# A change to a kernel

A Trainium2 kernel in Tile. Each change is traced through the code before it is run; then its result is given, and at the end why.

## The inputs

From the reference program:

~~~python
D_MODEL = 2048
BATCH = 1
SEQ = 512
DEPTH = 2
HEAD_DIM = 128
H_FOX = 6
H_DSA = 6
H_MEM = 4
D_FOX = H_FOX * HEAD_DIM
D_DSA = H_DSA * HEAD_DIM
D_MEMG = H_MEM * HEAD_DIM
D_MIX = D_FOX + D_DSA + D_MEMG
IDX_HEADS = 16
IDX_DIM = 64
INDEX_TOPK = 256
N_MEM = 256
Q_BLOCK = 128
ROPE_THETA = 10000.0
LN_EPS = 1e-5
ALPHA = (2 * DEPTH) ** 0.25
BETA = (8 * DEPTH) ** -0.25
NEG = -1e30
SPLITS = (
    D_FOX, D_FOX, D_FOX, D_FOX, H_FOX,
    D_DSA, D_DSA, D_DSA, D_DSA,
    IDX_HEADS * IDX_DIM, IDX_DIM, IDX_HEADS,
    D_MEMG, D_MEMG,
)
N_IN = sum(SPLITS)
kernel_name = "hybrid_fox_dsa_memory_deepnorm"
_drawn_inputs = setup_inputs
def setup_inputs(seed: int = 0) -> dict:
    key = jax.random.key(seed)
    ks = jax.random.split(key, 8)
    x = jax.random.normal(ks[0], (BATCH, SEQ, D_MODEL), jnp.float32)
    mem = jax.random.normal(ks[1], (BATCH, N_MEM, D_MODEL), jnp.float32)
    w_in = jax.random.normal(ks[2], (DEPTH, D_MODEL, N_IN), jnp.float32) * D_MODEL ** -0.5
    b_forget = 3.0 + 0.5 * jax.random.normal(ks[3], (DEPTH, H_FOX), jnp.float32)
    w_mem_kv = jax.random.normal(ks[4], (DEPTH, D_MODEL, 2 * D_MEMG), jnp.float32) * D_MODEL ** -0.5
    w_out = jax.random.normal(ks[5], (DEPTH, D_MIX, D_MODEL), jnp.float32) * (D_MIX ** -0.5) * BETA
    ln_gain = 1.0 + 0.05 * jax.random.normal(ks[6], (DEPTH, D_MODEL), jnp.float32)
    ln_bias = 0.02 * jax.random.normal(ks[7], (DEPTH, D_MODEL), jnp.float32)
    return {"x": x, "mem": mem, "w_in": w_in, "b_forget": b_forget, "w_mem_kv": w_mem_kv,
            "w_out": w_out, "ln_gain": ln_gain, "ln_bias": ln_bias}
def setup_inputs(seed=0):
    import zlib
    import numpy as np
    out = dict(_drawn_inputs(seed))
    spreads = {}
    factors = {'mem': 3.724, 'b_forget': 22.944, 'w_mem_kv': 3.653}
    for name, (base, spread) in spreads.items():
        noise = np.random.default_rng([zlib.crc32(name.encode()), seed]).standard_normal(out[name].shape)
        drawn = base * np.exp(spread * noise) if base else spread * noise
        out[name] = __import__('jax').numpy.asarray(drawn.astype(out[name].dtype))
    for name, factor in factors.items():
        out[name] = (out[name] * factor).astype(out[name].dtype)
    return out
~~~

## The kernel

This version passes the check below. Parts that the changes do not touch are left out, as marked.

~~~python
import math
import sys
from contextlib import ExitStack
import numpy as np
import concourse.bass as bass
import concourse.tile as tile
from concourse import mybir
from concourse._compat import with_exitstack
# ... lines 9 to 14 stand in the diff
P = 128
DM = 2048
SEQ = 512
NMEM = 256
DEPTH = 2
KT = DM // P
HD = 128
H_FOX, H_DSA, H_MEM = 6, 6, 4
NH = H_FOX + H_DSA + H_MEM
IDX_HEADS, IDX_DIM = 16, 64
TOPK = 128
# ... lines 26 to 30 left out
SCALE = HD ** -0.5
# ... lines 32 to 35 left out
FQ, FK, FV, FG, FL = 0, 768, 1536, 2304, 3072
DQ, DK, DV, DG = 3078, 3846, 4614, 5382
IQ, IK, IW, MQ, MG = 6150, 7174, 7238, 7254, 7766
# ... lines 39 to 42 left out
HEADS = (("f", 0), ("f", 1), ("d", 0), ("f", 4), ("d", 1), ("f", 2), ("f", 5), ("d", 2), ("f", 3),
# ... lines 44 to 49 left out
COUNTED = ("ck", "bt", "pr", "qh", "ql", "vraw", "tanh", "vh", "vl", "pthl", "y", "rope", "kmem", "vmem",
           "pm", "pth", "ptl", "yh", "yl")
def head_number(key):
    return key[1] + {"f": 0, "d": H_FOX, "m": H_FOX + H_DSA}[key[0]]
HEAD_GROUPS = tuple(tuple(head_number(k) for k in HEADS[i:i + 4]) for i in (0, 4, 8))
OUT_GROUPS = (*HEAD_GROUPS[:2], (12, 13, 14, 15), HEAD_GROUPS[2])
ORDER = [n for g in OUT_GROUPS for n in g]
PRODUCTS = {
    "P1": ("a", "A11", (0, 0), ((0, 0, 1), (0, 1, -1))),
    "P7": ("a", "S3", "T3", ((1, 1, -1),)),
    "Q4": ("a", "A22", "T4", ((1, 0, 1),)),
    "P2": ("b", "A12", (1, 0), ((0, 0, 1),)),
    "Q6": ("c", "S2", "T2", ((1, 0, -1),)),
    "Q5": ("c", "S1", "T1", ((1, 1, 1),)),
    "Q3": ("c", "S4", (1, 1), ((0, 1, 1),)),
}
# ... lines 66 to 72 stand in the diff
VAL_SECOND = (("Q5", 0), ("Q5", 1), ("Q3", 0), ("Q3", 1))
VAL_CHAIN = {"P1": "d", "P7": "a", "Q6": "a", "Q4": "a", "P2": "d", "Q5": "c", "Q3": "c"}
VAL_OPENS = ("P1", "P7", "Q5")
VAL_ENDS = ("Q4", "P2", "Q3")
GROWN = {"Q6": ("P7", (0, 0)), "Q4": ("Q6", (1, 0))}
PAIRED = {"T1": ((0, 0), (0, 1)), "T3": ((0, 1), (1, 1))}
def layer_chunks(l):
    out = [("small", l, 0, None)]
    for j in range(8):
        out.append(("iq", l, j, IQ + j * P))
    out += [("val", l, j, g) for j in range(2 * PAIRS) for g in range(4)]
    start = {"fq": FQ, "fk": FK, "dq": DQ, "dk": DK}
    out += [(c, l, h, start[c] + h * HD) for c, h in HEAD_CHUNKS]
# ... lines 86 to 89 left out
def all_chunks():
    out = []
    for l in range(DEPTH):
        out += [("mv", l, 0, g) for g in range(4)]
        out += [("mk", l, j, j * HD) for j in range(H_MEM)]
        out += layer_chunks(l)
    return out
def stream():
# ... lines 98 to 100 left out
    def product(kind, l, name, pair, gs=(0, 1)):
        right = PRODUCTS[name][2]
        for g in gs:
            at = lambda step: where[kind, l, 2 * pair + step[1], 2 * step[0] + g]
            if name in GROWN and (kind == "val" or name == "Q4"):
                of, step = GROWN[name]
                src = ("grown", (of, at(step)))
            elif kind == "val" and right in PAIRED and pair >= IN_DRAM:
                src = ("pair", tuple(at(step) for step in PAIRED[right]))
            elif isinstance(right, str):
                src = ("sum", (kind, l, right, pair, g))
            else:
                src = ("wall", at(right))
            out.append(({"val": "vs"}.get(kind, kind), l, (name, pair), g, src))
    for i, c in enumerate(wall):
        kind, l, j = c[:3]
        if kind == "out":
            if c == ("out", l, 0, 0):
                for name, pair in OUT_ORDER:
                    product("out", l, name, pair)
        elif kind == "val":
            if c == ("val", l, 0, 0):
                for order in (VAL_FIRST, VAL_SECOND):
                    for pair in range(PAIRS):
                        for name, g in order:
                            product("val", l, name, pair, (g,))
        else:
# ... lines 128 to 138 stand in the diff
    c[64:96] = np.tile(np.arange(IW, IW + 16), 2)
    c[96:128] = np.resize(np.arange(FL, FL + H_FOX), 32)
    return c
class Clock:
    def __init__(self):
        self.at = {"PE": 0.0, "ACT": 0.0, "DVE": 0.0, "POOL": 0.0}
        self.floor = 0.0
    def charge(self, eng, op, args, kw):
        if eng == "PE":
            n = args[0].shape[-1]
# ... lines 149 to 152 left out
            self.at["PE"] += took
# ... lines 154 to 156 left out
        else:
            some = [a for a in (*args[:2], kw.get("out")) if hasattr(a, "shape")]
            n = max(int(np.prod(a.shape[1:])) for a in some)
            if eng == "ACT":
                took = 0.00086 * n + (0.28 if kw.get("accum_out") is not None else 0.08)
                if not isinstance(kw.get("scale", 1.0), float):
                    took += 0.1
            elif eng == "DVE" and op == "tensor_scalar":
                took = 0.0007 * n + 0.07
            elif eng == "DVE":
# ... lines 167 to 171 left out
        self.at[eng] = max(self.at[eng], self.at["PE"], self.floor) + took
class Metered:
    def __init__(self, clock, eng, name):
        self.clock, self.eng, self.name = clock, eng, name
    def __getattr__(self, op):
        f = getattr(self.eng, op)
        def call(*args, **kw):
            self.clock.charge(self.name, op, args, kw)
            return f(*args, **kw)
        return call
class Engines:
    def __init__(self, nc, clock):
        self.sync = nc.sync
        self.tensor = Metered(clock, nc.tensor, "PE")
        self.vector = Metered(clock, nc.vector, "DVE")
        self.scalar = Metered(clock, nc.scalar, "ACT")
        self.gpsimd = Metered(clock, nc.gpsimd, "POOL")
# ... lines 189 to 202 left out
):
    clock = Clock()
    nc = Engines(tc.nc, clock)
    consts = ctx.enter_context(tc.tile_pool(name="consts", bufs=1))
# ... lines 207 to 211 left out
    dram = ctx.enter_context(tc.tile_pool(name="dram", bufs=1, space=bass.MemoryType.DRAM))
# ... lines 213 to 218 left out
    def slot(name, dt=F32, w=512):
        t = slots.tile([P, w], dt, tag="s", name=uid(name))
        if name in COUNTED:
            out_now.append(t)
        return t
# ... lines 224 to 228 left out
    def bank(name):
        return psum.tile([P, 512], F32, tag="b", name=uid(name))
# ... lines 231 to 234 left out
        clock.floor = clock.at["ACT"]
        split_lo(src, hi, lo)
        clock.floor = 0.0
    def split_hi(src, hi):
        nc.scalar.activation(hi, src, AF.Copy)
    def split_lo(src, hi, lo):
        nc.vector.tensor_tensor(lo, src, hi.bitcast(F32), op=ALU.subtract)
    def product(ps, a, b, start, stop, more=False):
        (ah, al), (bh, bl) = a, b
        nc.tensor.matmul(ps, ah, bh, start=start, stop=False, skip_group_check=more)
        nc.tensor.matmul(ps, ah, bl, start=False, stop=False, skip_group_check=more)
        nc.tensor.matmul(ps, al, bh, start=False, stop=stop, skip_group_check=more)
# ... lines 247 to 251 left out
    for i, (kind, l, j, g, (how, key)) in enumerate(chunks):
        if how == "grown":
            of = place[kind, l, (key[0], j[1]), g]
# ... lines 255 to 295 left out
    def grow_w(n):
        i, h = divmod(n, 2)
        if i in grows:
            to = grows[i]
# ... lines 300 to 308 left out
    def make_w(i, h):
        to = makes[i]
        of, lender = lends[to]
# ... lines 312 to 363 left out
    held = {i for pair in lends.values() for i in pair}
# ... lines 365 to 371 left out
        hi, lo = slot("memh", F32R), slot("meml", F32R)
# ... lines 373 to 379 left out
    def split_x(k):
        hi, lo = slot("xh", F32R), slot("xl", F32R)
        x = x_raw.pop(k)
# ... lines 383 to 391 left out
    ident = consts.tile([P, P], F32, name="ident")
    make_identity(tc.nc, ident)
    warm = psum.tile([P, 512], F32, tag="b", name="warm")
    for n in range(18):
        nc.tensor.transpose(warm[:, (n % 4) * P:(n % 4 + 1) * P], ident, ident)
    mhalf = consts.tile([P, 1], F32, name="mhalf")
    nc.gpsimd.memset(mhalf, -0.5)
    tabs = consts.tile([P, 2, SEQ], F32, name="tabs")
# ... lines 400 to 402 left out
    def load_tables():
        nc.sync.dma_start(bfc[96:96 + H_FOX, :], bf_in)
        nc.sync.dma_start(gcol.rearrange("p a b -> p (a b)"), gcol_in)
        nc.sync.dma_start(tabs.rearrange("p a b -> p (a b)"), tabs_in[:, :2 * SEQ])
    index_tabs = []
    def load_index_tables():
        for c in (2, 3):
            index_tabs.append(slot("tab"))
            nc.sync.dma_start(index_tabs[-1], tabs_in[:, c * SEQ:(c + 1) * SEQ])
# ... lines 412 to 415 left out
    def pool_waits():
        mark, seen = small("mark", 1), small("seen", 1)
        nc.vector.tensor_copy(mark, mhalf)
        nc.gpsimd.tensor_tensor(seen, mark, mhalf, op=ALU.mult)
    SUM_STEPS = {"T1": ((0, 0), (0, 1)), "T3": ((0, 1), (1, 1)), "T2": ("T1", (1, 1)),
                 "T4": ("T2", (1, 0))}
    def block(kind, l, pair, g, step):
        return wall[where[kind, l, 2 * pair + step[1], 2 * step[0] + g]]
    def add_weights(key, src):
        nc.gpsimd.dma_start(sums[key], src, accum_op=ALU.add, max_dma_last_dim=4 * DM)
    def weight_sums(kind, l, names, pairs, some=(0, 1)):
        for name in names:
            for n in some:
                step = SUM_STEPS[name][n]
                for pair in pairs:
                    for g in range(2):
                        key = (kind, l, name, pair, g)
                        if isinstance(step, str):
                            src = sums[kind, l, step, pair, g]
                        else:
                            src = block(kind, l, pair, g, step)
# ... lines 437 to 440 left out
                        else:
                            sums[key] = dram.tile([P, DM], F32, name=uid("sum"))
                            nc.gpsimd.dma_start(sums[key], src)
                        yield
    def paced(gen, steps=PACE):
        n = 0
        for _ in gen:
            n += 1
            while now[1] in ("kv", "second"):
                yield 1
            yield {"heads": 1, "out": 3, "index": 1 + n % 2}.get(now[1], steps)
    def value_sums(l):
        for name in ("T3", "T1"):
            for n in range(2):
                yield from weight_sums("val", l, (name,), range(IN_DRAM), (n,))
    def all_sums():
        for l in range(DEPTH):
            yield from paced(value_sums(l))
            yield from paced(weight_sums("out", l, ("T3", "T1", "T2"), range(2)))
# ... lines 460 to 466 stand in the diff
    active = []
    now = (0, "index")
    def begin(gen, wait=0, last=False, whole=False, but=None):
        active.append([wait, gen, last, whole, but])
    def tick(kind=None, half=False):
        for a in sorted(active, key=lambda a: a[2]):
            if half and a[3] or kind and a[4] == kind:
                continue
            if a[0] > 0:
                a[0] -= 1
# ... lines 477 to 481 left out
    def run_all():
        assert not flows
# ... lines 484 to 486 left out
    banks = {"held": 0, "main": 0}
    ahead = {"PE": 0.2, "ACT": 0.15, "DVE": 0.12, "POOL": 0.3}
    def flow(gen, age=None, due=1e9):
        f = [0.0, gen, None, 0, None, clock.at["PE"] if age is None else age, due]
# ... lines 491 to 493 left out
    def step_flow(f):
        eng = f[2]
        clock.floor = f[0]
        banks["held"] += f[3]
# ... lines 498 to 502 left out
        clock.floor = 0.0
        done = clock.at[eng] + ahead[eng] if eng else clock.at["PE"]
# ... lines 505 to 508 left out
    def free(n, eng):
        banks["held"] -= n
        freed.extend([clock.at[eng] + 0.1] * n)
    def fits(f, room):
        eng, t = f[2], clock.at["PE"]
        if f[4] is not None and not f[4]():
            return False
        if eng == "PE":
            return f[0] <= t and f[3] <= room
        return f[0] <= max(t, clock.at[eng]) and clock.at[eng] <= t + (SOON if now[1] == "heads" else LATER)
    def advance():
        while flows:
            t = clock.at["PE"]
            freed[:] = [x for x in freed if x > t]
            room = 8 - banks["main"] - banks["held"] - len(freed)
# ... lines 524 to 527 left out
    def drain(done):
        start = clock.at["PE"]
        while not done():
            advance()
            if not done():
                clock.at["PE"] += 0.2
            assert clock.at["PE"] < start + 100
    def finish_flow(f):
        f[6] = 0.0
        drain(lambda: f not in flows)
    gates, qs, ks = {}, {}, {}
    ys, left = {}, {}
# ... lines 540 to 553 stand in the diff
        kh, i, e = at // 8, at % 8 // 2, at % 2
        g = gates.pop(key)
        for t in range(2):
            if (kh, t, i) not in ys:
                ys[kh, t, i] = slot("y")
            c = slice(t * 256, (t + 1) * 256)
            nc.vector.scalar_tensor_tensor(ys[kh, t, i][:, e * 256:(e + 1) * 256], po[:, c], 0.5,
                                           g[:, c], op0=ALU.mult, op1=ALU.mult)
        free(1, "DVE")
        heads_done.append(n)
    def keep(*moves):
        for to, t in moves:
            nc.sync.dma_start(to, t.bitcast(F32))
        yield 1
    def keep_values(l, m, part, t):
        c = slice((2 * m + part) * HD, (2 * m + part + 1) * HD)
# ... lines 570 to 586 stand in the diff
        for qb in range(4):
            product(ps[qb // 2][:, (qb % 2) * 256:(qb % 2 + 1) * 256],
                    tuple(a[:, qb * P:(qb + 1) * P] for a in q), k2, True, True)
        yield "DVE",
        nm, sums, rec = small("nm", 4), small("sums", 4), small("rec", 4)
        for b in range(2):
            nc.vector.tensor_reduce(nm[:, 2 * b:2 * b + 2], ps[b].rearrange("p (a k) -> p a k", a=2),
                                    axis=AX.X, op=ALU.max, negate=True)
        nc.vector.tensor_scalar(nm, nm, SCALE, None, op0=ALU.mult)
        yield "ACT",
        pr = [slot("pm"), slot("pm")]
        for qb in range(4):
            cols = slice((qb % 2) * 256, (qb % 2 + 1) * 256)
            nc.scalar.activation(pr[qb // 2][:, cols], ps[qb // 2][:, cols], AF.Exp,
                                 bias=nm[:, qb:qb + 1], scale=SCALE, accum_out=sums[:, qb:qb + 1])
        free(2, "ACT")
# ... lines 603 to 609 stand in the diff
            cols = slice((qb % 2) * 256, (qb % 2 + 1) * 256)
            nc.vector.tensor_scalar(pr[qb // 2][:, cols], pr[qb // 2][:, cols], rec[:, qb:qb + 1],
                                    None, op0=ALU.mult)
        pt = []
        for m in range(2):
            yield "PE", 1
            tp = bank("ptm")
            for qb in range(4):
                c = (qb % 2) * 256 + m * P
                nc.tensor.transpose(tp[:, qb * P:(qb + 1) * P], pr[qb // 2][:, c:c + P], ident)
            hi, lo = slot("pth", F32R), slot("ptl", F32R)
            yield "ACT",
            split_hi(tp, hi)
            yield "DVE",
            split_lo(tp, hi, lo)
            free(1, "DVE")
            pt.append((hi, lo))
        del pr
        yield from gate(("m", j), ("mg", j), there)
        yield "PE", 1
        po = bank("po")
        for m in range(2):
            c = 2 * m * HD
# ... lines 633 to 657 stand in the diff
        cos_i, sin_i = index_tabs
        c = slice(first, SEQ)
        for a, b, n in QUARTERS[:rows // 32]:
            nc.scalar.activation(t2[a:a + n, c], ps[b:b + n, c], AF.Copy)
        nc.vector.tensor_tensor(t1[:rows, c], ps[:rows, c], cos_i[:rows, c], op=ALU.mult)
        nc.vector.tensor_tensor(t2[:rows, c], t2[:rows, c], sin_i[:rows, c], op=ALU.mult)
        eng.tensor_tensor(t1[:rows, c], t1[:rows, c], t2[:rows, c], op=ALU.subtract)
        return t1
    HALVES = ((0, 64, 64), (64, 0, 64))
    QUARTERS = ((0, 32, 32), (32, 0, 32), (64, 96, 32), (96, 64, 32))
    idx = {}
    forget = {}
    def small_work(l, sm):
        yield 1
        tp = bank("iwt")
        for qb in range(4):
            nc.tensor.transpose(tp[:, qb * P:(qb + 1) * P], sm[:, qb * P:(qb + 1) * P], ident)
        tq = tp.rearrange("p (a b) -> p a b", a=4)
        iw = small("iw", 64, bufs=2)
        nc.scalar.activation(iw.rearrange("p (a b) -> p a b", a=4), tq[:, :, 64:80], AF.Copy,
                             scale=IDX_HEADS ** -0.5)
# ... lines 679 to 682 left out
        nc.vector.scalar_tensor_tensor(e, x, -1.0, x, op0=ALU.mult, op1=ALU.min)
        nc.scalar.activation(e, e, AF.Exp)
        yield 2
        nc.vector.tensor_scalar(d, e, 2.0, None, op0=ALU.add)
        nc.vector.reciprocal(d, d)
        nc.vector.tensor_tensor(s, e, d, op=ALU.mult)
        nc.vector.tensor_tensor(s2, s, s, op=ALU.mult)
        nc.vector.tensor_scalar(q, s2, 1.0 / 17, None, op0=ALU.mult)
        for n in (15, 13, 11, 9, 7, 5, 3):
            nc.vector.scalar_tensor_tensor(q, q, 1.0 / n, s2, op0=ALU.add, op1=ALU.mult)
            if n in (13, 9, 5):
                yield 1
        nc.vector.scalar_tensor_tensor(q, q, 1.0, s, op0=ALU.add, op1=ALU.mult)
        nc.vector.tensor_scalar(x, x, 0.0, None, op0=ALU.min)
        nc.vector.scalar_tensor_tensor(q, q, -2.0, x, op0=ALU.mult, op1=ALU.add)
        yield 2
        tp = bank("lft")
        for qb in range(4):
            nc.tensor.transpose(tp[:H_FOX, qb * P:(qb + 1) * P],
                                q[:, qb * H_FOX:(qb + 1) * H_FOX], ident)
# ... lines 703 to 705 left out
        nc.vector.tensor_tensor_scan(crow[r], ones[r], tp[r], 0.0, op0=ALU.mult, op1=ALU.add)
        nc.gpsimd.dma_start(crow_d[l], crow[r])
        yield 3
        tp = bank("cqt")
        for qb in range(4):
            nc.tensor.transpose(tp[:, qb * H_FOX:(qb + 1) * H_FOX],
                                crow[r, qb * P:(qb + 1) * P], ident[r, r])
        cq = small("cq", w, bufs=2)
        nc.scalar.activation(cq, tp[:, :w], AF.Copy, scale=1 / SCALE)
        forget["cq"] = cq
    cks, biases, bias_at = {}, {}, {}
    def load_ck(l, h):
        cks[h] = slot("ck")
        nc.sync.dma_start(cks[h], bass.AP(tensor=crow_d[l].tensor, offset=crow_d[l].offset + h * SEQ,
                                          ap=[[0, P], [1, SEQ]]))
        flow(forget_bias(h, clock.at["PE"] + 9))
    def forget_bias(h, there):
        yield "POOL", 0, there
        ck = cks.pop(h)
        bt = biases[h] = [slot("bt", w=w) for w in BANK_W]
        for qb in range(4):
            b, off, w = PACK[qb]
            c = qb * H_FOX + h
            nc.gpsimd.tensor_scalar(bt[b][:, off:off + w], ck[:, :w], -1 / SCALE,
                                    forget["cq"][:, c:c + 1], op0=ALU.mult, op1=ALU.add)
            d = bt[b][:, off + w - P:off + w]
            nc.gpsimd.affine_select(out=d, in_=d, compare_op=ALU.is_ge, fill=NEG, base=0,
                                    pattern=[[-1, P]], channel_multiplier=1)
        bias_at[h] = clock.at["POOL"] + ahead["POOL"]
    def index_parts(j, t):
        for e in range(2):
            s = slot("iqs", F32R)
            r, o = (slice(0, 64), slice(64, 128)) if e == 0 else (slice(64, 128), slice(0, 64))
            c = slice(P, SEQ)
            nc.scalar.activation(s[r, c], t[r, c], AF.Copy)
# ... lines 741 to 743 left out
    def index_scores(l):
# ... lines 745 to 747 left out
        for h in range(IDX_HEADS):
            st = idx.pop(("q", h))
            ps = [bank("ix") for _ in range(3)]
# ... lines 751 to 755 left out
            for qb in (1, 2, 3):
                b, off, w = PACK[qb]
                rel = slot("rel", w=w)
                nc.scalar.activation(rel, ps[b][:, off:off + w], AF.Relu, scale=IDX_DIM ** -0.5)
                wq = iw[:, qb * 16 + h:qb * 16 + h + 1]
                a = acc[b][:, off:off + w]
                if h == 0:
                    nc.vector.tensor_scalar(a, rel, wq, None, op0=ALU.mult)
                else:
                    nc.vector.scalar_tensor_tensor(a, rel, wq, a, op0=ALU.mult, op1=ALU.add)
# ... lines 766 to 768 left out
        nc.gpsimd.affine_select(out=a0, in_=a0, compare_op=ALU.is_ge, fill=NEG, base=0,
                                pattern=[[-1, P]], channel_multiplier=1)
        for qb in (1, 2, 3):
            b, off, w = PACK[qb]
            d = acc[b][:, off + w - P:off + w]
            nc.gpsimd.affine_select(out=d, in_=d, compare_op=ALU.is_ge, fill=NEG, base=0,
                                    pattern=[[-1, P]], channel_multiplier=1)
        masks[l] = acc
        del idx["k"]
    def top_keys(l):
        acc = masks[l]
        for qb in (1, 2, 3):
# ... lines 781 to 789 left out
            nc.vector.tensor_scalar(a, a, TAKEN / 2, NEG, op0=ALU.is_gt, op1=ALU.mult)
        chosen.add(l)
    def attend(l, turn_no, kind, h):
        key = (kind, h)
        def ready():
            return (len(started) >= turn_no and len(working) < ACTIVE
                    and enough(R_ATTEND + 3 * (kind == "d")) and key in qs and key in ks and qk_at.get(key, 1e9) <= clock.at["PE"]
                    and (kind == "d" or bias_at.get(h, 1e9) <= clock.at["PE"]))
        n = HEADS.index(key)
        yield "PE", 0, 0.0, ready
# ... lines 800 to 807 stand in the diff
        else:
            assert l in chosen
            bt, pr = masks[l], {}
        q, k = qs.pop(key), ks.pop(key)
        del qk_at[key]
        nm, sums, rec = small("nm", 4), small("sums", 4), small("rec", 4)
        scored, turns, rest = [], [], []
        def scores(b, blocks):
            yield "PE", 1
            ps = bank("s")
            for qb in blocks:
# ... lines 819 to 821 left out
            yield "DVE",
            if kind == "d":
                pr[b] = slot("pr", w=BANK_W[b])
            for qb in blocks:
                _, off, w = PACK[qb]
                c = slice(off, off + w)
                nc.vector.tensor_tensor_reduce(pr[b][:, c], ps[:, c], bt[b][:, c], -SCALE, -TAKEN,
                                               ALU.add, ALU.min, nm[:, qb:qb + 1])
            free(1, "DVE")
            yield "ACT",
            for qb in blocks:
                _, off, w = PACK[qb]
                c = slice(off, off + w)
                nc.scalar.activation(pr[b][:, c], pr[b][:, c], AF.Exp, bias=nm[:, qb:qb + 1],
                                     scale=-1.0, accum_out=sums[:, qb:qb + 1])
            scored.append(clock.at["ACT"] + ahead["ACT"])
        def after(done, n):
            return lambda: len(done) == n and max(done) <= clock.at["PE"]
        for b, blocks in ((2, (3,)), (0, (0, 2)), (1, (1,))):
            flow(scores(b, blocks), age)
        yield "DVE", 0, 0.0, after(scored, 3)
        del q, k
        nc.vector.reciprocal(rec, sums)
        yield "ACT",
        for qb in (3, 1, 0, 2):
            b, off, w = PACK[qb]
            c = slice(off, off + w)
            nc.scalar.activation(pr[b][:, c], pr[b][:, c], AF.Copy, scale=rec[:, qb:qb + 1])
        pt = {}
        def turn(tb, kts):
            yield "PE", 1, clock.at["ACT"] + ahead["ACT"] + 0.3
            tp = bank("pt")
            for kt in kts:
                _, toff = PT_PACK[kt]
                for qb in range(kt, 4):
                    b, off, w = PACK[qb]
                    nc.tensor.transpose(tp[:, toff + (qb - kt) * P:toff + (qb - kt + 1) * P],
                                        pr[b][:, off + kt * P:off + (kt + 1) * P], ident)
# ... lines 860 to 863 left out
            split_hi(tp[:, :w], pt[tb][0])
            yield "DVE",
            split_lo(tp[:, :w], *pt[tb])
            free(1, "DVE")
            turns.append(clock.at["DVE"] + ahead["DVE"])
        def gates_of():
            yield from gate(key, ("g", key), there)
            turns.append(clock.at["DVE"] + ahead["DVE"])
        def values_of():
            yield "ACT", 0, v_there
            v = slot("vh", F32R), slot("vl", F32R)
            t = vraw.pop(("v", key))
            split_hi(t, v[0])
# ... lines 877 to 879 left out
            turns.append(clock.at["POOL"] + ahead["POOL"])
# ... lines 881 to 884 left out
        yield "PE", 1, 0.0, after(turns, 5)
        po, v = bank("po"), rest[0]
        for kt in range(4):
            tb, toff = PT_PACK[kt]
            w = SEQ - kt * P
            product(po[:, kt * P:], tuple(a[:, kt * P:(kt + 1) * P] for a in v),
                    tuple(a[:, toff:toff + w] for a in pt[tb]), kt == 0, kt == 3)
        yield "DVE",
        heads_out(head_number(key), key, po)
        working.remove(key)
# ... lines 895 to 924 stand in the diff
            nc.vector.tensor_tensor(t, t, ys[1, 1, i], op=ALU.add)
            yield from operand_steps("S2", i, t)
        for i in range(4):
            yield "DVE", 0, 0.0, at(4)
            yield from operand_steps("A22", i, ys.pop((1, 1, i)))
        for i in range(4):
            yield "DVE", 0, 0.0, at(5)
            t = ys.pop((0, 0, i))
            nc.vector.tensor_tensor(t, t, ys["S2", i], op=ALU.subtract)
            yield from operand_steps("S1", i, t)
        for i in range(4):
            yield "DVE", 0, 0.0, at(6 + i // 2)
            yield from operand_steps("A12", i, ys[1, 0, i])
            t = ys.pop((1, 0, i))
            nc.vector.tensor_tensor(t, t, ys.pop(("S2", i)), op=ALU.subtract)
            yield from operand_steps("S4", i, t)
    place_out = [0]
    vx, vleft, vraw = {}, {}, {}
    def x_block(t, kh, i, e, part):
        return xT[8 * kh + 2 * i + e][part].bitcast(F32)[:, t * 256:(t + 1) * 256]
    def val_sum(name, i, terms, into=None):
        sums = {t: vx.get((t, i), into) for t, _, _ in terms if isinstance(t, str)}
        dst = vx[name, i] = into or slot("vx")
        for e in range(2):
            d = dst[:, e * 256:(e + 1) * 256]
            halves = [sums[t][:, e * 256:(e + 1) * 256] if isinstance(t, str)
                      else x_block(*t, i, e, h) for t, h, _ in terms]
            acc, signs = halves[0], [op for _, _, op in terms]
            for x, op in zip(halves[1:], signs[1:]):
                nc.vector.tensor_tensor(d, acc, x, op=op)
                acc = d
    def val_hi(name, i):
        hi, lo = vleft[name, i] = slot("vxh", F32R), slot("vxl", F32R)
        nc.scalar.activation(hi, vx[name, i], AF.Copy)
    def val_lo(name, i):
        hi, lo = vleft[name, i]
        t = vx[name, i] if name == "S3" else vx.pop((name, i))
        nc.vector.tensor_tensor(lo, t, hi.bitcast(F32), op=ALU.subtract)
    def first_sum(k, x):
        i, e = divmod(k, 2)
        if i < 4:
            if e == 0:
                vx["S3", i] = slot("vx")
            nc.vector.tensor_tensor(vx["S3", i][:, e * 256:(e + 1) * 256], x[:, 0:256], x[:, 256:512],
                                    op=ALU.subtract)
    def first_operands():
        for i in range(4):
            val_hi("S3", i)
            yield 1
            val_lo("S3", i)
            yield 1
    def val_operands():
        add, sub = ALU.add, ALU.subtract
        a11, a12, a21, a22 = (0, 0), (0, 1), (1, 0), (1, 1)
        for i in range(4):
            val_sum("S2", i, (("S3", 0, add), (a22, 0, add), (a22, 1, add)), vx.pop(("S3", i)))
            yield 1
            hi, lo = vleft["S2", i] = slot("vxh", F32R), slot("vxl", F32R)
            nc.scalar.activation(hi, vx["S2", i], AF.Copy, scale=-1.0)
            yield 1
            nc.vector.scalar_tensor_tensor(lo, vx["S2", i], -1.0, hi.bitcast(F32),
                                           op0=ALU.mult, op1=ALU.subtract)
        yield from wait_for("P7")
        making.append("S1")
        for n in range(9):
            if n < 4:
                val_sum("S1", n, ((a11, 0, add), ("S2", 0, sub), (a11, 1, add)))
            elif n < 8:
                val_sum("S4", n - 4, ((a12, 0, add), ("S2", 0, sub), (a12, 1, add)),
                        vx.pop(("S2", n - 4)))
            yield 1
            if n == 4:
                yield from wait_for("Q6")
# ... lines 998 to 1008 left out
    def val_left(name, i, e, st):
        if name in ("A11", "A12", "A22"):
# ... lines 1011 to 1013 left out
        c = e * 256 + st * P
        return tuple(a[:, c:c + P] for a in vleft[name, i])
    def val_out(name, pair, ps):
        if pair == PAIRS - 1:
            val_done.append(name)
            for k in [k for k in vleft if k[0] == PRODUCTS[name][1]]:
                del vleft[k]
        j = 2 * pair
        for st in range(2):
            m1, m7 = ("M1", pair, st), ("M7", pair, st)
            if name in ("P1", "P7"):
# ... lines 1025 to 1033 stand in the diff
                                               op1=ALU.subtract)
                nc.vector.tensor_tensor(e, e, d, op=ALU.add)
                begin(store_v(d, (j + 1, 2 + st)), 1)
                begin(store_v(e, (j + 1, st)), 1)
# ... lines 1038 to 1048 stand in the diff
        j, st = key
        to = v_d[j][st * P:(st + 1) * P, :]
        if add:
            nc.gpsimd.dma_start(to, t, accum_op=ALU.add)
        else:
            nc.gpsimd.dma_start(to, t)
        yield 1
    def load_head(key, j, c):
        assert all(stored[j, st] == 1 + j % 2 for st in range(4))
        t = vraw[key] = slot("vraw")
# ... lines 1059 to 1084 stand in the diff
        if key[0] == "d":
            yield "DVE",
            yield from rope_parts(ps, to, key)
        else:
            yield "ACT",
            yield from plain_parts(ps, to, key)
        if name == "k":
            qk_at[key] = clock.at["DVE"] + 0.2
    started, working = [], []
    def fetched_head(l, n, key):
        yield "PE", 0, 0.0, lambda: len(started) >= n - 1 and enough(R_LOAD)
# ... lines 1096 to 1098 left out
        yield "PE", 0, qk_there[key], lambda: len(started) >= n - 1 and enough(R_QK)
        yield from qk_head(key)
    def bias_only(l, n, h):
        yield "PE", 0, 0.0, lambda: len(started) >= n - 1 and enough(R_LOAD)
        load_ck(l, h)
    def mem_turn(l, n, j):
        yield "PE", 0, 0.0, lambda: len(started) >= n and enough(R_MEM)
        started.append(("m", j))
        yield from mem_head(l, j)
    def start_heads(l):
        del started[:], working[:]
        for n, key in enumerate(START):
# ... lines 1111 to 1115 left out
            elif key[0] == "f":
# ... lines 1117 to 1123 left out
    def norm_stats(st):
        mv, rs = small("mv", 2, bufs=4), small("rs", 1, bufs=4)
        nc.vector.bn_aggr(mv, stats.pop(st).rearrange("p (a b) -> p a b", a=8))
        nc.vector.tensor_scalar(rs, mv[:, 1:2], LN_EPS, None, op0=ALU.add)
# ... lines 1128 to 1138 left out
    def normalise(st, c, mv, rs):
        nc.vector.tensor_scalar(z[st, c], z[st, c], mv[:, 0:1], rs, op0=ALU.subtract, op1=ALU.mult)
    def next_x():
        def store(st, c):
            nc.gpsimd.dma_start(x1_d[st * P:(st + 1) * P, c * 512:(c + 1) * 512], z.pop((st, c)))
# ... lines 1144 to 1148 left out
        for k in range(KT):
            c, o = divmod(k, 4)
            tp = bank("xt")
            for st in range(4):
                nc.tensor.transpose(tp[:, st * P:(st + 1) * P], z[st, c][:, o * P:(o + 1) * P], ident)
            xf, hi, lo = slot("xf"), slot("xh", F32R), slot("xl", F32R)
            nc.scalar.activation(xf, tp, AF.Identity, bias=gcol[:, 1, k:k + 1],
                                 scale=gcol[:, 0, k:k + 1])
            nc.scalar.activation(hi, xf, AF.Copy)
# ... lines 1158 to 1166 left out
        for st in range(4):
# ... lines 1168 to 1197 left out
    def residual(st, dc, ps, sign=1, c=slice(0, 512), last=False):
        t = z[st, dc][:, c]
        op = ALU.add if sign > 0 else ALU.subtract
        if (st, dc) not in terms:
            terms[st, dc] = True
            nc.vector.scalar_tensor_tensor(t, t, ALPHA, ps, op0=ALU.mult, op1=op)
# ... lines 1204 to 1215 left out
    def finish(st):
        mv, rs = norm_stats(st)
        nmr = small("nmr", 1)
        nc.vector.tensor_scalar(nmr, mv[:, 0:1], rs, -1.0, op0=ALU.mult, op1=ALU.mult)
        for c in range(4):
            yield 1
            t = z.pop((st, c))
            nc.scalar.activation(t, t, AF.Identity, bias=nmr, scale=rs)
            nc.vector.tensor_tensor(t, t, rows["g", c], op=ALU.mult)
            nc.gpsimd.dma_start(out[st * P:(st + 1) * P, c * 512:(c + 1) * 512], t,
                                accum_op=ALU.add)
    def finish_at_once(st):
        mv, rs = norm_stats(st)
        t = [z.pop((st, c)) for c in range(4)]
        for n in range(6):
            if n < 4:
                nc.vector.scalar_tensor_tensor(t[n], t[n], mv[:, 0:1], rows["g", n],
                                               op0=ALU.subtract, op1=ALU.mult)
            if n > 1:
                c = n - 2
                nc.vector.scalar_tensor_tensor(t[c], t[c], rs, rows["b", c], op0=ALU.mult,
                                               op1=ALU.add)
# ... lines 1238 to 1242 left out
    def rows_product(ps, st, some, start, stop, more=False, c=slice(0, 512)):
# ... lines 1244 to 1250 left out
    for i, (kind, l, j, col, _) in enumerate(chunks):
        late = last_half(i)
        if kind == "out":
            step = OUT_ORDER.index(j)
            name, pair = j
            drain(lambda: (PRODUCTS[name][1], 2 * col + 1) in left)
            chain, aname, _, targets = PRODUCTS[name]
            opens = name in ("P1", "P2", "Q6")
            if col == 0:
                if opens:
                    chains[chain, pair] = [bank("z"), bank("z")]
                zs = chains[chain, pair]
                for st, dc in RES_LOADS.get(step, ()):
                    load_res(l, st, dc)
                place_out[0] = step
        elif kind == "vs":
            name, pair = j
            aname = PRODUCTS[name][1]
            opens = name in VAL_OPENS
# ... lines 1270 to 1275 stand in the diff
                out_ps = {m: bank("v") for m in range(2)}
        else:
            ps = bank("c")
            if (kind, j) in HEAD_CHUNKS:
                banks["held"] += 1
        for h in range(2):
            n = 2 * i + h
            grow_w(n + 2)
            if i > 0:
                late_half = i > 8 and i + 2 < len(chunks) and chunks[i + 2][4][0] != "pair"
                if late_half:
                    load_w(i + 2, 2, (h,))
                elif h == 0:
                    load_w(i + 2)
            if h == 0 and i > 0:
# ... lines 1291 to 1293 left out
                elif i == 7:
# ... lines 1295 to 1298 left out
            if n in splits:
                finish_flow(splits.pop(n))
            if h == 0 and (kind, j) == HEAD_CHUNKS[-1]:
                flow(out_operands())
            if (kind, j) in HEAD_CHUNKS:
                splits[n + 3] = flow(split_steps(n + 3), 1e9, clock.at["PE"] + DUE)
# ... lines 1305 to 1309 left out
            if kind == "out" and late:
                for e, w in enumerate(parts[n]):
                    kept.append((left[aname, 2 * col + h], e, w))
                    rows_product(zs[0], 0, kept[-1:], len(kept) == 1, h == col == e == 1, not opens)
                if h == col == 1:
                    residual(0, (2, 3)[name == "Q3"], zs[0], last=True)
                if len(kept) == 16:
# ... lines 1317 to 1319 left out
                    for c in (0, 256):
                        ps = bank("z")
# ... lines 1322 to 1325 left out
            elif kind == "out":
                for st in range(2):
                    for e in range(2):
                        r = slice(e * 256 + st * P, e * 256 + (st + 1) * P)
                        product(zs[st], tuple(a[:, r] for a in left[aname, 2 * col + h]),
# ... lines 1331 to 1334 left out
            elif kind == "vs":
# ... lines 1336 to 1341 left out
            elif kind == "mv":
# ... lines 1343 to 1349 left out
            elif kind == "mk":
# ... lines 1351 to 1356 left out
            else:
                cols = slice(P if kind == "iq" else 0, SEQ)
# ... lines 1359 to 1384 left out
        elif (kind, j) in HEAD_CHUNKS:
# ... lines 1386 to 1493 left out
        np.asarray(a) for a in (x, mem, w_in, b_forget, w_mem_kv, w_out, ln_gain, ln_bias))
# ... lines 1495 to 1534 left out
~~~

## The check

Each version is built for the chip and then run in the instruction-level simulator with its race detector on. The run must end, and the outputs must be finite and agree with the reference within bounds. A version can fail by a data race, a semaphore race, a deadlock, NaN or inf, wrong values, a read of memory that it has not written, or a refusal by the build. The simulator fills memory that was never written with NaN and refuses most reads of bytes that still belong to an earlier tile. Tile gives a tile its slot at its first write; tiles of one tag take their slots in the order in which the code first writes them, while other ready work may be reordered; a deadlock over slots is found when the kernel is built.

## Change 1, to the kernel above

~~~diff
--- before.py
+++ after.py
@@ -9,6 +9,7 @@
 from concourse.masks import make_identity
 F32 = mybir.dt.float32
 F32R = mybir.dt.float32r
+U16 = mybir.dt.uint16
 AF = mybir.ActivationFunctionType
 ALU = mybir.AluOpType
 AX = mybir.AxisListType
@@ -66,7 +67,9 @@
 OUT_ORDER = (("P1", 0), ("P1", 1), ("P7", 0), ("P7", 1), ("Q6", 0), ("Q6", 1), ("Q4", 0), ("Q4", 1),
              ("Q5", 0), ("Q5", 1), ("P2", 0), ("Q3", 0), ("P2", 1), ("Q3", 1))
 PAIRS = 6
-MEMQ, FOXQ, DSAQ, VALUES, GATES = 0, 2, 4, 6, 9
+MEMQ, MEMG = 0, 1
+QK = {"f": (2, 4), "d": (6, 8)}
+VALUES, GATES = (3, 5, 7), (10, 9, 11)
 IN_DRAM = 1
 VAL_FIRST = (("P1", 0), ("P1", 1), ("P7", 0), ("P7", 1), ("P2", 0), ("Q6", 0), ("Q6", 1), ("P2", 1),
              ("Q4", 0), ("Q4", 1))
@@ -128,11 +131,12 @@
             out.append((*c, ("wall", i)))
     return out
 def value_columns(j):
-    c = [np.arange(b, b + 4 * HD) for b in (MQ, MG, FQ, FK, DQ, DK)]
-    for starts in ({"f": FV, "d": DV}, {"f": FG, "d": DG}):
-        c += [np.arange(HD) + starts[k] + h * HD for k, h in HEADS]
-    c = np.concatenate(c)
-    return c[j * 512:(j + 1) * 512]
+    four = {MEMQ: MQ, MEMG: MG, QK["f"][0]: FQ, QK["f"][1]: FK, QK["d"][0]: DQ, QK["d"][1]: DK}
+    if j in four:
+        return np.arange(four[j], four[j] + 4 * HD)
+    blocks, starts = (VALUES, {"f": FV, "d": DV}) if j in VALUES else (GATES, {"f": FG, "d": DG})
+    n = 4 * blocks.index(j)
+    return np.concatenate([np.arange(HD) + starts[k] + h * HD for k, h in HEADS[n:n + 4]])
 def small_columns():
     c = np.zeros(P, np.int64)
     c[0:64] = np.arange(IK, IK + 64)
@@ -460,7 +464,9 @@
             while l + 1 < DEPTH and now[0] == l:
                 yield 1
     crow_d = [dram.tile([H_FOX, SEQ], F32, name=f"crow{l}") for l in range(DEPTH)]
-    v_d = {j: dram.tile([SEQ, 512], F32, name=f"v{j}") for j in range(2 * PAIRS)}
+    v_d = {j: dram.tile([SEQ, 512], F32, name=f"v{j}") for j in range(1, 2 * PAIRS, 2)}
+    vt_d = {j: dram.tile([4, 2 * SEQ, HD], U16, name=f"vt{j}") for j in range(2 * PAIRS)
+            if j not in VALUES}
     x1_d = dram.tile([SEQ, DM], F32, name="x1")
     km_d = [[dram.tile([P, 512], F32, name=f"km{l}{j}") for j in range(H_MEM)] for l in range(DEPTH)]
     vm_d = [dram.tile([H_MEM, P, 512], F32, name=f"vm{l}") for l in range(DEPTH)]
@@ -540,14 +546,11 @@
     heads_done = []
     masks, chosen, making = {}, set(), []
     def gate(key, of, there):
-        yield "PE", 1, there
-        ps = turned(of, "gt")
-        yield "ACT",
-        t = slot("tanh")
-        nc.scalar.activation(t, ps, AF.Tanh, scale=0.5)
+        yield "ACT", 0, there
+        g, t = vraw.pop(of), slot("tanh")
+        nc.scalar.activation(t, g, AF.Tanh, scale=0.5)
         yield "DVE",
-        nc.vector.scalar_tensor_tensor(t, t, 1.0, ps, op0=ALU.add, op1=ALU.mult)
-        free(1, "DVE")
+        nc.vector.scalar_tensor_tensor(t, t, 1.0, g, op0=ALU.add, op1=ALU.mult)
         gates[key] = t
     def heads_out(n, key, po):
         at = ORDER.index(n)
@@ -570,17 +573,16 @@
         begin(keep((vm_d[l].rearrange("h p c -> p h c")[:, :, c],
                     t.rearrange("p (h c) -> p h c", h=H_MEM))), 4)
     def mem_head(l, j):
-        there = load_head(("mq", j), MEMQ, j)
+        there = load_turned(("mq", j), MEMQ, j)
         km = slot("kmem", F32R)
         nc.sync.dma_start(km.bitcast(F32), km_d[l][j])
-        yield "PE", 1, there + 3
-        tp = turned(("mq", j), "qk")
+        yield "ACT", 0, there + 3
+        tp = vraw.pop(("mq", j))
         q = slot("qh", F32R), slot("ql", F32R)
-        yield "ACT",
         split_hi(tp, q[0])
         yield "DVE",
         split_lo(tp, *q)
-        free(1, "DVE")
+        del tp
         yield "PE", 2
         k2 = (km[:, 0:256], km[:, 256:512])
         ps = [bank("sm"), bank("sm")]
@@ -603,7 +605,7 @@
         del km, k2, q
         vm = slot("vmem", F32R)
         nc.sync.dma_start(vm.bitcast(F32), vm_d[l][j])
-        there = load_head(("mg", j), MEMQ + 1, j)
+        there = load_turned(("mg", j), MEMG, j)
         yield "DVE",
         nc.vector.reciprocal(rec, sums)
         for qb in range(4):
@@ -633,25 +635,27 @@
             product(po, (vm[:, c:c + HD], vm[:, c + HD:c + 2 * HD]), pt[m], m == 0, m == 1)
         yield "DVE",
         heads_out(H_FOX + H_DSA + j, ("m", j), po)
-    def rope_parts(ps, to, key):
+    def rope_parts(ps, to, key, held=True):
         t1, t2 = slot("rope"), slot("rope")
         nc.vector.tensor_tensor(t1, ps, cos_d, op=ALU.mult)
         for a, b, n in HALVES:
             nc.vector.tensor_tensor(t2[a:a + n], ps[b:b + n], sin_d[b:b + n], op=ALU.mult)
         nc.vector.tensor_tensor(t1, t1, t2, op=ALU.add)
-        free(1, "DVE")
+        if held:
+            free(1, "DVE")
         yield "ACT",
         hi, lo = slot("qh", F32R), slot("ql", F32R)
         split_hi(t1, hi)
         yield "DVE",
         split_lo(t1, hi, lo)
         to[key] = (hi, lo)
-    def plain_parts(ps, to, key):
+    def plain_parts(ps, to, key, held=True):
         hi, lo = slot("qh", F32R), slot("ql", F32R)
         split_hi(ps, hi)
         yield "DVE",
         split_lo(ps, hi, lo)
-        free(1, "DVE")
+        if held:
+            free(1, "DVE")
         to[key] = (hi, lo)
     def index_rope(ps, rows, first, eng):
         t1, t2 = slot("rope"), slot("rope")
@@ -800,8 +804,8 @@
         age = clock.at["PE"]
         started.append(key)
         working.append(key)
-        there = load_head(("g", key), GATES + n // 4, n % 4)
-        v_there = load_head(("v", key), VALUES + n // 4, n % 4)
+        there = load_turned(("g", key), GATES[n // 4], n % 4)
+        v_there = load_head(("v", key), VALUES[n // 4], n % 4)
         if kind == "f":
             bt = pr = biases.pop(h)
             del bias_at[h]
@@ -895,30 +899,24 @@
     def out_operands():
         def ready():
             return enough(2) and all(n in heads_done for n in ORDER[:8])
+        def operand_steps(name, i, t, before=(("ACT",),)):
+            yield from before
+            hi, lo = slot("yh", F32R), slot("yl", F32R)
+            split_hi(t, hi)
+            yield "DVE",
+            split_lo(t, hi, lo)
+            left[name, i] = hi, lo
         for i in range(4):
             yield "ACT", 0, 0.0, ready
-            left["A11", i] = slot("yh", F32R), slot("yl", F32R)
-            split_hi(ys[0, 0, i], left["A11", i][0])
-            yield "DVE",
-            split_lo(ys[0, 0, i], *left["A11", i])
+            yield from operand_steps("A11", i, ys[0, 0, i], ())
         for i in range(4):
             yield "DVE", 0, 0.0, lambda: now[1] == "out"
             a, b = ys[0, 0, i], ys[0, 1, i]
             nc.vector.tensor_tensor(b, a, b, op=ALU.subtract)
-            yield "ACT",
-            left["S3", i] = slot("yh", F32R), slot("yl", F32R)
-            split_hi(b, left["S3", i][0])
-            yield "DVE",
-            split_lo(b, *left["S3", i])
+            yield from operand_steps("S3", i, b)
         def at(n, i=None):
             return lambda: (now[1] == "out" and place_out[0] >= n
                             and (i is None or all(ORDER[8 + 2 * i + e] in heads_done for e in (0, 1))))
-        def operand_steps(name, i, t):
-            yield "ACT",
-            left[name, i] = slot("yh", F32R), slot("yl", F32R)
-            split_hi(t, left[name, i][0])
-            yield "DVE",
-            split_lo(t, *left[name, i])
         for i in range(4):
             yield "DVE", 0, 0.0, at(2, i)
             t = ys["S2", i] = ys.pop((0, 1, i))
@@ -1025,9 +1023,7 @@
                 d = vraw[m1 if name == "P1" else m7] = slot("vraw")
                 nc.scalar.activation(d, ps[st], AF.Copy)
             elif name == "P2":
-                d = slot("vraw")
-                nc.scalar.activation(d, ps[st], AF.Copy)
-                begin(store_v(d, (j, st)), 1)
+                begin(store_turned(halves(ps[st]), (j, st)), 1)
             elif name == "Q6":
                 d, e = slot("vraw"), vraw.pop(m7)
                 nc.vector.scalar_tensor_tensor(d, ps[st], -1.0, vraw[m1], op0=ALU.mult,
@@ -1038,11 +1034,21 @@
             elif name == "Q4":
                 d = vraw.pop(m1)
                 nc.vector.tensor_tensor(d, d, ps[st], op=ALU.add)
-                begin(store_v(d, (j, 2 + st)), 1)
-            else:
+                begin(store_sum(d, (j, 2 + st)), 1)
+            elif j + 1 in VALUES:
                 d = slot("vraw")
                 nc.scalar.activation(d, ps[st], AF.Copy)
                 begin(store_v(d, (j + 1, st + 2 * (name == "Q5")), True), 1)
+            else:
+                d = vraw.pop(("base", st))
+                nc.vector.tensor_tensor(d, d, ps[st], op=ALU.add)
+                begin(store_sum(d, (j + 1, st + 2 * (name == "Q5"))))
+    def load_base(name, pair):
+        for st in range(2):
+            r = st + 2 * (name == "Q5")
+            assert stored[2 * pair + 1, r] == 1
+            t = vraw["base", st] = slot("vraw")
+            nc.sync.dma_start(t, v_d[2 * pair + 1][r * P:(r + 1) * P, :])
     stored = {}
     def store_v(t, key, add=False):
         stored[key] = stored.get(key, 0) + 1
@@ -1059,26 +1065,37 @@
         nc.sync.dma_start(t.rearrange("p (s c) -> p s c", s=4),
                           v_d[j].rearrange("(s p) c -> p s c", s=4)[:, :, c * HD:(c + 1) * HD])
         return clock.at["PE"] + 9
-    def turned(key, name):
-        t = vraw.pop(key)
-        tp = bank(name)
-        for st in range(4):
-            nc.tensor.transpose(tp[:, st * P:(st + 1) * P], t[:, st * P:(st + 1) * P], ident)
-        return tp
+    def halves(t):
+        u = slot("halves", U16, 1024)
+        nc.scalar.activation(u.rearrange("p (h e c) -> p h e c", h=4, e=2),
+                             t.bitcast(U16).rearrange("p (h c e) -> p h e c", h=4, e=2), AF.Copy)
+        return u
+    def store_turned(u, key):
+        stored[key] = stored.get(key, 0) + 1
+        j, st = key
+        to = vt_d[j].rearrange("h (s e) c -> s h e c", e=2)[st * P:(st + 1) * P]
+        nc.gpsimd.dma_start(to.rearrange("s h e c -> s h (e c)"),
+                            u.rearrange("p (h w) -> p h w", h=4))
+        yield 1
+    def store_sum(d, key):
+        u = halves(d)
+        del d
+        yield 1
+        yield from store_turned(u, key)
+    def load_turned(key, j, c):
+        assert all(stored[j, st] == 1 + j % 2 for st in range(4))
+        t = vraw[key] = slot("vraw")
+        nc.sync.dma_start_transpose(t.bitcast(U16).rearrange("p (a r) -> p a r", a=1), vt_d[j][c])
+        return clock.at["PE"] + 9
     qk_at, qk_there = {}, {}
     def load_qk(key):
         for e in range(2):
-            qk_there[key] = load_head(("qk"[e], key), (FOXQ if key[0] == "f" else DSAQ) + e, key[1])
+            qk_there[key] = load_turned(("qk"[e], key), QK[key[0]][e], key[1])
     def qk_head(key):
         for name, to in (("q", qs), ("k", ks)):
-            yield "PE", 1, qk_there[key]
-            t = turned((name, key), "qk")
-            if key[0] == "d":
-                yield "DVE",
-                yield from rope_parts(t, to, key)
-            else:
-                yield "ACT",
-                yield from plain_parts(t, to, key)
+            rope = key[0] == "d"
+            yield "DVE" if rope else "ACT", 0, qk_there[key]
+            yield from (rope_parts if rope else plain_parts)(vraw.pop((name, key)), to, key, False)
         qk_at[key] = clock.at["DVE"] + 0.2
     def chunk_parts(key, name, ps):
         to = qs if name == "q" else ks
@@ -1270,6 +1287,8 @@
             if col == 0:
                 if opens:
                     chains[VAL_CHAIN[name], pair] = [bank("v"), bank("v")]
+                if name in ("Q5", "Q3") and 2 * pair + 1 not in VALUES:
+                    load_base(name, pair)
             zs = chains[VAL_CHAIN[name], pair]
         elif kind == "mv":
             if col == 0:
~~~

### Trace

**Step 1. Inventory.**
- `U16` dtype added.
- Block numbers: `MEMQ, MEMG = 0, 1`; `QK` = 2, 4, 6, 8; `VALUES = (3, 5, 7)`; `GATES = (10, 9, 11)`.
- `value_columns` rewritten.
- DRAM: `v_d` only for odd j; new `vt_d[j]` of shape [4, 1024, 128] U16 for j not in `VALUES`.
- `gate`: no transpose bank; reads the tile from `vraw`.
- `mem_head`: `load_turned` for q and gate; one bank and one `free` fewer.
- `rope_parts`, `plain_parts`: flag `held`.
- `attend`: `load_turned` for the gate.
- `out_operands`: `left` is filled after the low half.
- `val_out`: P2, Q4, Q5, Q3 store paths; new `load_base`, `halves`, `store_turned`, `store_sum`, `load_turned`; `turned` removed; `qk_head` shortened.
- Main loop: `load_base` at col 0 of Q5 and Q3.

**Step 2. Column map.** The twelve numbers 0,1 | 2,4 | 6,8 | 3,5,7 | 10,9,11 cover 0..11 once. For j=10, `blocks.index(j)` is 0, so the columns are heads `HEADS[0:4]`. A head with n=2 loads `GATES[0]`=10, column 2. For n=5, `GATES[1]`=9, column 1, and block 9 holds `HEADS[4:8]`. For n=11, block 11, column 3. Write and read use the same tuple, so the permutation is consistent.

**Step 3. Which tensor exists for each store?** P2 and Q4 store to even j; no even j is in `VALUES`, so `vt_d[j]` exists. Q6 stores to `v_d[j+1]`, odd, which exists. Q5 and Q3 with j+1 in {3,5,7} accumulate into `v_d`; with j+1 in {1,9,11} they use `load_base` and `vt_d[j+1]`. `load_head` is left only for values, 3, 5 and 7. No missing key.

**Step 4. The `stored` asserts.** Even j: P2 gives (j,0),(j,1) count 1; Q4 gives (j,2),(j,3) count 1; `load_turned` wants 1+0=1. Odd 1, 9, 11: Q6 gives all four rows count 1; `load_base` wants 1; `store_turned` raises it to 2; the load wants 2. Is Q6's deferred increment done before Q5? For pair 5, Q6 is followed by P2 and Q4 of that pair, then by the second pass from pair 0 through pair 4 before Q5 of pair 5. Block 11 is needed only from the ninth head on, after the value chunks. The reset between layers is not printed, but its counts are as before.

**Step 5. `base` key.** Q5 loads r = st+2, Q3 loads r = st; `val_out` writes rows `st + 2 * (name == "Q5")`, the same. The key has no pair in it. Could Q3's load overwrite Q5's tile before the pop? Q3 continues chain "c" in the same banks, so Q5's result must be read before Q3's first matmul; the calling line, within 1386-1493, is left out. Nothing printed contradicts a call at the end of Q5's chunks, with `load_base` at the top of Q3's col 0.

**Step 6. Arithmetic of the sum.** Formerly base + ps through an accumulating DMA; now `tensor_tensor(d, d, ps[st])`, one SBUF and one PSUM input, which VectorE may take. `load_base` reads through sync what gpsimd's DMA wrote. Queue order would not order them, but both touch the pool tile `v_d[..]`, whose dependencies Tile tracks.

**Step 7. `halves` by hand.** Source [128, 512] fp32 seen as 1024 u16, index (h·128+c)·2+e. Destination index h·256+e·128+c. Slot size: 1024·2 = 2048 bytes, equal to 512·4. ScalarE computes in fp32; an integer up to 65535 passes exactly, whatever the float's bits are, so no NaN can arise. For P2 the source is PSUM as u16: reads of any dtype at an element-aligned address are allowed (the Trainium skill, PSUM page), and the write goes to SBUF, so the narrow-write hazard does not apply. Three free dimensions after the partition fit a 4-D pattern.

**Step 8. Store layout.** `vt_d[j]` row 2s+e, column c. View "s h e c" has strides 256, 131072, 128, 1; (e c) merges to 256 contiguous. Block st=3 takes s=384..511. `u` is (h w) with w = e·128+c. Both sides are [128, 4, 256]. Token s, head h, half e, dim c lands at [h, 2s+e, c].

**Step 9. Transposed load.** Input [1024, 128] u16; output partition c, free position r=2s+e. Seen as fp32, element s of partition c has half 0 in the low position, half 1 in the high one. s=0: rows 0,1; s=255: rows 510,511; s=511: rows 1022,1023. This equals what four PE transposes produced, [dim, token]. The DMA page asks for a 2-byte dtype, HWDGE, SBUF destination, partition count a multiple of 16 and 32-byte alignment: all hold on `nc.sync` with 128 partitions and a 2048-byte slot. Every printed transpose goes through sync, and Tile serializes transposing streams anyway. The exact output rank wanted by the builder call is not stated; [128, 1, 1024] reads as rows by groups of 128 columns and is self-consistent.

**Step 10. Operands that moved from PSUM to SBUF.** `rope_parts` now has `ps[b:b + n]` and `sin_d[b:b + n]`, both in SBUF. Different start quadrants would matter; both start at b (0 or 64). `t1` uses both at 0. In `gate`, `t` and `g` start at 0. `split_lo` likewise.

**Step 11. Bank accounting.** Each removed `yield "PE", 1` must lose its `free(1, …)`. `gate`: both gone. `mem_head`: both gone; the later `"PE", 2` still meets `free(2, "ACT")`. `qk_head` passes `held=False`. `chunk_parts` uses the default True, and the main loop still raises `banks["held"]` there. Balanced.

**Step 12. `out_operands`.** `yield from before` yields `("ACT",)`; for A11 the preceding yield already names ACT and `before` is empty. `left` is now set after `split_lo`. Can the main loop's `drain` starve? `place_out` is set after the drain: S2 needs ≥2, used at step 4; A22 ≥4, used at 6; S1 ≥5, used at 8; A12 and S4 ≥6 and 7, used at 10 and 11. Each threshold is reached earlier, so late registration only makes the drain stricter.

**Step 13. Slots of tag "s".** Added: two base tiles through a Q5 or Q3 product, and brief `halves` tiles. In the second pass the four M1/M7 tiles of the first pass are gone. A base tile is written, added to, copied and released by instructions later in the code that need only `ps`; the copy then needs one more slot. The slot count is left out, so the total cannot be formed. `halves` is not in `COUNTED`, but its life ends at its own store. Elsewhere, removed transposes shorten nothing that held slots.

**Step 14. Reuse across layers.** Layer 1 overwrites `vt_d` after layer 0's transposed reads; these are same-tile DRAM accesses under Tile's tracking. The pool tiles have separate names, like `v_d`.

**Step 15. Weighing.** No fault was found. The riskiest new access is the u16 transpose into the fp32 slot; `vt_d[j].rearrange("h (s e) c -> s h e c", e=2)` together with `t.bitcast(U16)` makes the half order match. Remaining doubts are the builder's form for the transpose and the unseen slot count. The forecast is a pass.

Verdict before the run: it passes the check (chance of passing: 77 in 100).

### Result

The version passed the check. It also gave the right result on a Trainium2 chip.

## Why change 1 passed

A near version read memory that it had not written, or went out of bounds:

~~~text
RuntimeError: Attempt to read data for sbuf tensor yl_1620_7591 (id: 1418) accessed memory that's potentially conflicting with
  - xl_155_744 (line 224, id: 158)
~~~

From that version to this one:

~~~diff
--- before.py
+++ after.py
@@ -900,28 +900,22 @@
         def ready():
             return enough(2) and all(n in heads_done for n in ORDER[:8])
+        def operand_steps(name, i, t, before=(("ACT",),)):
+            yield from before
+            hi, lo = slot("yh", F32R), slot("yl", F32R)
+            split_hi(t, hi)
+            yield "DVE",
+            split_lo(t, hi, lo)
+            left[name, i] = hi, lo
         for i in range(4):
             yield "ACT", 0, 0.0, ready
-            left["A11", i] = slot("yh", F32R), slot("yl", F32R)
-            split_hi(ys[0, 0, i], left["A11", i][0])
-            yield "DVE",
-            split_lo(ys[0, 0, i], *left["A11", i])
+            yield from operand_steps("A11", i, ys[0, 0, i], ())
         for i in range(4):
             yield "DVE", 0, 0.0, lambda: now[1] == "out"
             a, b = ys[0, 0, i], ys[0, 1, i]
             nc.vector.tensor_tensor(b, a, b, op=ALU.subtract)
-            yield "ACT",
-            left["S3", i] = slot("yh", F32R), slot("yl", F32R)
-            split_hi(b, left["S3", i][0])
-            yield "DVE",
-            split_lo(b, *left["S3", i])
+            yield from operand_steps("S3", i, b)
         def at(n, i=None):
             return lambda: (now[1] == "out" and place_out[0] >= n
                             and (i is None or all(ORDER[8 + 2 * i + e] in heads_done for e in (0, 1))))
-        def operand_steps(name, i, t):
-            yield "ACT",
-            left[name, i] = slot("yh", F32R), slot("yl", F32R)
-            split_hi(t, left[name, i][0])
-            yield "DVE",
-            split_lo(t, *left[name, i])
         for i in range(4):
             yield "DVE", 0, 0.0, at(2, i)
~~~

The riskiest place is the hand-over of output operands. The main loop emits matmuls as soon as `drain(lambda: (PRODUCTS[name][1], 2 * col + 1) in left)` ends. This version writes `left[name, i] = hi, lo` after `split_lo(t, hi, lo)`, so the key appears only when both halves have been written in code order, and Tile has a writer to order each read behind.

The near version set `left[...] = slot("yh", F32R), slot("yl", F32R)` before `split_hi`, then did `yield "DVE",`, and only on a later resume ran `split_lo`. The drain could end in that gap. The product then reads `yl`, which has had no first write; the bytes still belong to `xl_155_744`, as the message about `yl_1620_7591` says. Which operand (A11, S3 or a later one) it was is not named. The drain tests only the last index of each pair, so the odd one is likely.

The kernel before the change registered just as early and passed. Likely the modelled clock resumed `split_lo` before each drain ended; no printed line enforced it. The deciding rules come from the code (key after write) and the check's stated refusal of bytes of an earlier tile.

The trace in hindsight. The forecast was right. No step that decides the case is false, but step 13's list of added slot use is incomplete: without the transposes, the `vraw` tiles of gates, queries and keys stay held through `tanh`, `rope_parts` or `split_lo`, where formerly they ended at the transpose. Step 12 bears on the case: its thresholds recount correctly (S2 from 2, used at 4; A22 from 4, used at 6; S1 from 5, used at 8; A12 and S4 from 6 and 7, used at 10 and 11). It asked only whether late registration could starve the drain, and never said that early registration lets a matmul read an unwritten `yl`. Steps 7 to 9 and 11 close the layout and bank risks. Step 5 rested on the left-out call of `val_out`, step 9 on the builder's transpose form, step 13 on the unseen slot count; the pass settles all three for this version, and the chip result confirms the transpose.

To carry over. Where a Python generator publishes a tile in a table that another loop polls before emitting readers, check that the entry is made after the last write to every published tile, with no `yield` between entry and write.
